# A change to a kernel

A Trainium2 kernel in raw Bass. Each change is traced through the code before it is run; then its result is given, and at the end why.

## The inputs

From the reference program:

~~~python
D_MODEL = 1024
BATCH = 1
SEQ = 512
DEPTH = 2
GRID_W = 64
CTX_LEN = 256
ATTN_HEADS = 4
ATTN_HEAD_DIM = 64
ATTN_V_DIM = 2 * ATTN_HEAD_DIM
ATTN_WIDTH = ATTN_HEADS * ATTN_V_DIM
QK_WIDTH = ATTN_HEADS * 2 * ATTN_HEAD_DIM
POOL_WINDOWS = (2, 4, 8, 16)
POOL_WIDTH = D_MODEL // 4
POOL_GROUP = POOL_WIDTH // len(POOL_WINDOWS)
CONV_WIDTH = D_MODEL // 4
CONV_KERNEL = 31
CONV_PAD = CONV_KERNEL // 2
MIX_WIDTH = ATTN_WIDTH + POOL_WIDTH + CONV_WIDTH
IN_WIDTH = 2 * QK_WIDTH + ATTN_WIDTH + POOL_WIDTH + 2 * CONV_WIDTH
SPLITS = (QK_WIDTH, 2 * QK_WIDTH, 2 * QK_WIDTH + ATTN_WIDTH,
          2 * QK_WIDTH + ATTN_WIDTH + POOL_WIDTH,
          2 * QK_WIDTH + ATTN_WIDTH + POOL_WIDTH + CONV_WIDTH)
FFN_HIDDEN = ((8 * D_MODEL + 3 * 256 - 1) // (3 * 256)) * 256
ROPE_THETA = 10000.0
EPS = 1e-6
BLOCK_Q = 128
DEPTH_2 = 1
V_HEAD_DIM = 128
QK_NOPE_DIM = 128
QK_ROPE_DIM = 64
Q_LORA_RANK = 256
KV_LORA_RANK = 256
MLA_HEADS = D_MODEL // (2 * V_HEAD_DIM)
def setup_inputs(seed=0):
    out = dict(first_inputs(seed))
    for name, value in second_inputs(seed + 1).items():
        if name != "x":
            out[name + "_2"] = value
    return out
def setup_inputs(seed=0):
    import zlib
    import numpy as np
    out = dict(_drawn_inputs(seed))
    spreads = {}
    factors = {'b_mod': 3.061,
     'norm1_g': 8.0,
     'q_norm_g': 8.0,
     'k_norm_g': 8.0,
     'lambda_q1': 6.71,
     'lambda_k1': 8.0,
     'lambda_q2': 27.064,
     'lambda_k2': 2.846,
     'subln_g': 46.277,
     'pool_scale': 8.0,
     'conv_dw_b': 64.0,
     'conv_ln_g': 64.0,
     'conv_ln_b': 64.0,
     'norm2_g': 6.446,
     'ctx_2': 6.376,
     'c_ctx_2': 2.701,
     'b_mod_2': 2.929,
     'g_norm_mix_2': 4.187,
     'g_norm_ffn_2': 16.298,
     'g_q_norm_2': 24.841,
     'w_uq_2': 3.503,
     'g_kv_norm_2': 24.499,
     'lb_fwd_2': 8.0,
     'lb_bwd_2': 8.0,
     'g_hgrn_norm_2': 44.445}
    for name, (base, spread) in spreads.items():
        noise = np.random.default_rng([zlib.crc32(name.encode()), seed]).standard_normal(out[name].shape)
        drawn = base * np.exp(spread * noise) if base else spread * noise
        out[name] = __import__('jax').numpy.asarray(drawn.astype(out[name].dtype))
    for name, factor in factors.items():
        out[name] = (out[name] * factor).astype(out[name].dtype)
    return out
~~~

## The kernel

This version passes the check below. Parts that the changes do not touch are left out, as marked.

~~~python
import math
from contextlib import ExitStack
import numpy as np
import concourse.bass as bass
from concourse import mybir
F32 = mybir.dt.float32
F32R = mybir.dt.float32r
I32 = mybir.dt.int32
ALU = mybir.AluOpType
ACT = mybir.ActivationFunctionType
AXX = mybir.AxisListType.X
P = 128
D = 1024
KD = D // P
LAT, CTX = 512, 256
TOK = LAT + CTX
GRID_W = 64
EPS = 1e-6
THETA = 10000.0
HEADS = 4
DH = 64
# ... lines 22 to 32 left out
CHUNK = 64
NCH = TOK // CHUNK
NCH_LAT = LAT // CHUNK
# ... lines 36 to 40 left out
C_ID, C_ONE, C_BLK, C_SWA, C_SWB, C_MF, C_MB, C_INVI, C_INVE, C_EPS, C_N = (
    0, 128, 256, 384, 512, 640, 768, 896, 898, 930, 932)
def constants():
# ... lines 44 to 50 left out
    same = i[:, None] // CHUNK == i[None] // CHUNK
    c[:, C_MF:C_MF + P] = same & (i[:, None] <= i[None])
    c[:, C_MB:C_MB + P] = same & (i[:, None] >= i[None])
    for t in range(2):
        for half in range(2):
            w = WINDOWS[2 * t + half]
            rows = slice(64 * half, 64 * half + 64)
            c[rows, C_INVI + t] = np.float32(1.0 / w)
            left = [min(w, j + w - w // 2) for j in range(WPAD)]
            right = [min(w, WPAD - j + w // 2) for j in range(WPAD)]
            c[rows, C_INVE + 16 * t:C_INVE + 16 * t + 16] = (w / np.array(left + right)).astype(np.float32)
# ... lines 62 to 64 left out
    row, col = (tok // GRID_W).astype(np.float32), (tok % GRID_W).astype(np.float32)
    freq = (THETA ** (-np.arange(0, 32, 2, dtype=np.float32) / 32)).astype(np.float32)
    ang = np.concatenate([row[:, None] * freq, col[:, None] * freq], 1).astype(np.float32).T
# ... lines 68 to 87 left out
def program(nc, a, out, layers=3):
# ... lines 89 to 100 left out
    for l in range(3):
        us = []
        for h in range(HEADS):
            if l == 2:
                us += [dict(h=h, q=q * P, i=q, last=q == 3, k0=0, nk=TOK, g0=0, gw=LAT) for q in range(4)]
                continue
            us += [dict(h=h, q=q * P, i=q % 2, last=q % 2 == 1, k0=0, nk=TOK, g0=q // 2 * 2 * P, gw=2 * P)
                   for q in range(4)]
            if l == 0:
                us += [dict(h=h, q=LAT + q * P, i=q, last=q == 1, k0=LAT, nk=CTX, g0=LAT, gw=CTX) for q in range(2)]
# ... lines 111 to 158 left out
    with ctx:
# ... lines 160 to 163 left out
        const = sb("const", [P, C_N])
# ... lines 165 to 254 left out
        g_masked = mod_flat[:, HEADS * TOK:HEADS * TOK + 1024].rearrange("p (d s) -> p d s", d=2)
# ... lines 256 to 275 left out
        g_q2 = [spare_x(0), spare_x(2)]
        g_k = [halves(g_later(2 * TOK, LAT)), spare_x(3)]
# ... lines 278 to 282 left out
        def at_token(buffer, t, width):
            return buffer[:, t // half, t % half:t % half + width]
        ffn_sg = xg
        ffn_h = sq
        ps = ctx.enter_context(nc.psum_tensor("ps", [P, 4096], F32))
        ident = const[:, C_ID:C_ID + P]
        ones = const[:, C_ONE:C_ONE + P]
        eps = const[:, C_EPS:C_EPS + 1]
# ... lines 291 to 328 left out
        g_turned, g_a, g_kn, g_ds, g_am, g_s, g_o, g_saved = (sem("g_turned"), sem("g_a"), sem("g_kn"), sem("g_ds"),
                                                              sem("g_am"), sem("g_s"), sem("g_o"), sem("g_saved"))
# ... lines 331 to 355 left out
        def pair_out(copy, m, at):
# ... lines 357 to 359 left out
            else:
                ins = copy(modc[:, l % 2, 4 * p:4 * p + 4, 0:1], ps[:, at:at + 4].unsqueeze(2))
# ... lines 362 to 367 left out
        def pair_save(copy, n):
            if turned_pair(n):
                (l, p), first = pair_in_block[n], turn_columns(n, 0, 0) % 1024
# ... lines 371 to 373 left out
                frm = frm[:, :, first:first + 2 * chains * P].rearrange("p r (e c q) -> p r e c q", e=2, c=chains)
# ... lines 375 to 397 left out
        def _(sp):
            sp.dma_start(const[:, :], a["const"]).then_inc(const_in, 16)
# ... lines 400 to 407 left out
            def load_pair(m):
# ... lines 409 to 414 left out
                for ring in range(2):
                    cols = slice(512 * p + 256 * ring, 512 * p + 256 * ring + 256)
                    sp.dma_start(mod_w[:, ring, :].rearrange("p (k n) -> p k n", n=256),
                                 w_mod[l][:, cols].rearrange("(k p) n -> p k n", p=P)).then_inc(mod_landed, 16)
                cols = slice(512 * p, 512 * p + 512)
                sp.dma_start(mod_bias[0:1, :, :], b_mod[l][cols].rearrange("(o s n) -> o s n", o=1, s=2)
# ... lines 421 to 430 left out
            if layers > 2:
                late = load_after[base_ffn[0] + 36]
                assert late == [(2, 0)]
                del load_after[base_ffn[0] + 36]
                load_after[base_out[1] + 3] = late
# ... lines 436 to 446 left out
            def load_in(l, b):
# ... lines 448 to 455 left out
                for first, width in pieces:
                    src = w_in[l][:, first:first + width].rearrange("(k p) n -> p k n", p=P)
# ... lines 458 to 463 left out
            def load_cols(n, s, weights, cols, k):
                sp.wait_ge(lo_ready, n - 1)
                to = raw[:, s, 0:k * 256].rearrange("p (k n) -> p k n", n=256)
                src = weights[:, cols].rearrange("(k p) n -> p k n", p=P)
# ... lines 468 to 479 left out
            for l in range(layers):
# ... lines 481 to 499 left out
                for b in range(4):
                    load_cols(base_out[l] + b, b % 2, w_out[l], slice(256 * b, 256 * b + 256), KD)
# ... lines 502 to 517 left out
                for b_up, b_down, g0, g in ffn_blocks(l):
                    for i in range(g):
# ... lines 520 to 523 left out
                        cols = slice((g0 + i) * P, (g0 + i) * P + P)
                        for half, weights in ((0, w_gate[l]), (128, w_up[l])):
                            sp.dma_start(to[:, :, half:half + 128],
                                         weights[:, cols].rearrange("(k p) n -> p k n", p=P)
                                         ).then_inc(w_landed[s], 16)
                        load_pairs_after(n)
                    for b in range(4):
                        load_cols(b_down + b, b % 2, w_down[l][g0 * P:(g0 + g) * P, :], slice(256 * b, 256 * b + 256), g)
# ... lines 532 to 547 left out
        def token_columns(pe, at, square, tiles, first, last):
            for j in range(tiles):
                ins = pe.matmul(ps[:, at + j:at + j + 1], square[:, P * j:P * j + P], ones[:, 0:1],
                                start=first and j == 0, stop=last, skip_group_check=True)
# ... lines 552 to 556 left out
        def spread(engine, to, root, tiles):
            to, root = to.rearrange("p (j f) -> p j f", f=P), root.unsqueeze(2).to_broadcast([P, tiles, P])
# ... lines 559 to 572 left out
        def attention_pe(pe, l, scores, values):
            us, nc_ = units[l], comps[l]
            def score(u, c):
# ... lines 576 to 581 left out
                for k0, kw in pieces:
                    for j, (q, keys) in enumerate(terms):
                        ins = pe.matmul(ps[:, at + k0:at + k0 + kw], q, keys(v["k0"] + k0, kw),
                                        start=(j == 0), stop=(j == len(terms) - 1))
                ins.then_inc(at_s, 1)
            def turn(u, step):
# ... lines 588 to 593 left out
                first, end = turn_steps(us[u])[step]
                for k in range(first, end):
                    at = TURN_AT + P * (k - first)
                    ins = pe.transpose(ps[:, at:at + P], probs[:, u % 2, 0, P * k:P * k + P], ident)
                ins.then_inc(at_t, 1)
            def times_v(u):
# ... lines 600 to 606 left out
                for k in range(nk):
                    ins = pe.matmul(ps[:, PV_AT:PV_AT + gw], values(us[u]["k0"] // P + k, us[u]["h"]), probs_t[:, k, 0:gw],
# ... lines 609 to 624 left out
        def attention_act(act, l, output, saved=None):
# ... lines 626 to 635 left out
            def copy_turned(u, step):
# ... lines 637 to 641 left out
                (first, end), i = turn_steps(us[u])[step], us[u]["i"]
                act.activation(probs_t[:, first:end, P * i:P * i + P],
                               ps[:, TURN_AT:TURN_AT + P * (end - first)].rearrange("p (k q) -> p k q", q=P), ACT.Copy
# ... lines 645 to 689 left out
        def q_hi(h, q0, q1):
            if h == 3:
                return swap_hi[:, 2 * TOK + q0:2 * TOK + q1] if q1 <= LAT else far_hi[:, 3 * TOK + q0 - LAT:3 * TOK + q1 - LAT]
            return (swap_hi, sq_hi[:, 0, :], far_hi)[h][:, q0:q1]
        def k_hi(h, k0, k1):
            base = (swap_hi[:, TOK:2 * TOK], sq_hi[:, 1, :], far_hi[:, TOK:2 * TOK], far_hi[:, 2 * TOK:3 * TOK])[h]
            return base[:, k0:k1]
# ... lines 697 to 715 left out
        def double_pe(pe, l, values, before_last):
            us = units[l]
            def score(u):
                v = us[u]
                h, q0 = v["h"], v["q"]
# ... lines 721 to 724 left out
                def product(c, j, k0, k1):
                    rows = slice(DH * c, DH * c + DH)
                    q = (qk_lo[:, h, q0:q0 + P] if j == 1 else q_hi(h, q0, q0 + P))[rows, :]
                    k = (qk_lo[:, 4 + h, k0:k1] if j == 2 else k_hi(h, k0, k1))[rows, :]
                    at = double_at(u, v, c) + k0 - v["k0"]
                    return pe.matmul(ps[:, at:at + k1 - k0], q, k, start=(j == 0), stop=(j == 2))
                if v["nk"] == TOK:
# ... lines 732 to 737 left out
                    pe.wait_ge(at_tail, 16 * l + 4 * h + q0 // P + 1)
# ... lines 739 to 745 left out
            def turn(u):
# ... lines 747 to 749 left out
                for step, (first, end) in enumerate(turn_steps(us[u])):
                    if step and pv_number(l, u):
                        pe.wait_ge(at_saved, pv_number(l, u))
                    for k in range(first, end):
# ... lines 754 to 756 left out
            def times_v(u):
# ... lines 758 to 763 left out
                for k in range(nk):
                    ins = pe.matmul(ps[:, PV2_AT:PV2_AT + 256], values(us[u]["k0"] // P + k, us[u]["h"]),
# ... lines 766 to 789 left out
        def double_act(act, l, output, saved, before_last, before_save):
# ... lines 791 to 802 left out
            def copy_turned(u):
# ... lines 804 to 807 left out
                for step, (first, end) in enumerate(turn_steps(us[u])):
                    act.wait_ge(at_t, turn_number(l, u) + step + 1)
                    act.activation(probs_t[:, first:end, to:to + P],
                                   ps[:, TURN_AT + P * first:TURN_AT + P * end].rearrange("p (k q) -> p k q", q=P), ACT.Copy
# ... lines 812 to 819 left out
            def first():
# ... lines 821 to 840 left out
            return first, rest
# ... lines 842 to 885 left out
                if n < base_out[l]:
                    return KD * in_width(l, n - base_in[l])
                if n < base_ffn[l]:
                    return KD * 256
                for b_up, b_down, g0, g in ffn_blocks(l):
                    if n < b_down:
                        return KD * 256
                    if n < b_down + 4:
                        return g * 256
            return 0
        def norm_tokens(ni):
            return TOK if ni < 6 and ni % 2 == 0 else tok_all[min(ni // 2, 2)]
        def spans(width):
            return [(0, LAT), (LAT, CTX)] if width == TOK else [(0, LAT)]
        ORDER = [list(range(NCH_LAT, NCH)) + list(range(NCH_LAT)),
                 list(range(NCH - 1, NCH_LAT - 1, -1)) + list(range(NCH_LAT - 1, -1, -1))]
        STATE = [5, 6, 7, 0, 1, 2, 3, 4, 5, 6, 7]
        KEYS_AT, A_AT, O_AT = 1536, 2560, 3584
        def state_at(c):
            place = {8: 0, 9: 0, 10: 1, 11: 1, 0: 2, 1: 2, 2: 3, 3: 3}
            if c in place:
                return 1536 + 512 * (c % 2) + P * place[c]
            return {4: 3072, 6: 3200, 5: 2560, 7: 2688}[c]
        def first_piece(b):
            return sum(LAST_PIECES[:b])
        def piece_at(j):
            return 512 * (j % 3)
        NORM_SUMS_AT, WIDE_AT, Q_AT, ROPE_AT, K_SWAP_AT, Q_SWAP_AT = 3072, 512, (0, 1536, 2048, 2560), (3072, 3584), 2048, (0, 1536)
        def last_layer_pe(pe, products, block_ready, views):
            def project(b, weave):
                n, w = base_in[2] + b, in_width(2, b)
                wh, wl = views(n % 2, KD, w)
                early = [t[:, 0:early_floats(n)].rearrange("p (k n) -> p k n", n=w) for t in (early_hi, early_lo)]
                pe.wait_ge(lo_ready, n + 1)
                tiles = w // P
                for i in range(LAST_PIECES[b]):
                    j = first_piece(b) + i
                    pe.wait_ge(in_free, j - 2)
                    for t in (range(tiles) if i == tiles else [i]):
                        at, t0, tw = piece_at(j), 0, LAT
                        if i == tiles:
                            at, t0, tw = at + CTX * t, LAT, CTX
                        for k in range(KD):
                            if (i, k) in weave and (i < tiles or t == 0):
                                weave[i, k]()
                            is_early = n in early_blocks and (k + 1) * w <= EARLY
                            for r, (part, v) in enumerate(((0, h_hi), (0, h_lo), (1, h_hi))):
                                weight = (early[part] if is_early else (wh, wl)[part])[:, k, P * t:P * t + P]
                                ins = pe.matmul(ps[:, at:at + tw], weight, v[:, k, t0:t0 + tw],
                                                start=(k == 0 and r == 0), stop=(k == KD - 1 and r == 2))
                    if i + 1 < LAST_PIECES[b]:
                        ins.then_inc(in_tile, 1)
                ins.then_inc(gemm_done, 1)
            def project_values(b, weave):
                n = base_in[2] + b
                wh, wl = views(n % 2, KD, 256)
                pe.wait_ge(lo_ready, n + 1)
                for t in range(TOK // P):
                    j = first_piece(b) + t // 2
                    if t % 2 == 0:
                        pe.wait_ge(in_free, j - 2)
                    if t in weave:
                        weave[t]()
                    at = piece_at(j) + 256 * (t % 2)
                    for k in range(KD):
                        for i, (w, v) in enumerate(((wh, h_hi), (wh, h_lo), (wl, h_hi))):
                            ins = pe.matmul(ps[:, at:at + 256], v[:, k, P * t:P * t + P], w[:, k, :],
                                            start=(k == 0 and i == 0), stop=(k == KD - 1 and i == 2))
                    if t in (1, 3):
                        ins.then_inc(in_tile, 1)
                ins.then_inc(gemm_done, 1)
            def keys(e):
                h, d = e // 2, e % 2
                pe.wait_ge(g_kl, e + 1)
                if e >= 1:
                    pe.wait_ge(g_kn, e)
                for t in range(TOK // P):
                    ins = pe.transpose(ps[:, KEYS_AT + P * t:KEYS_AT + P * t + P], g_l[d][:, P * t:P * t + P], ident)
                ins.then_inc(g_turned, 1)
                pe.wait_ge(g_qk, e + 1)
# ... lines 966 to 979 stand in the diff
                pe.wait_ge(g_kn, e + 1)
                pe.wait_ge(g_am, e + 1)
                pe.wait_ge(in_free, first_piece(4 * (h // 2) + 3) + 3)
                if e >= 1:
                    pe.wait_ge(g_s, e)
                for c in ORDER[d][:-1]:
                    rows = slice(CHUNK * (c % 2), CHUNK * (c % 2) + CHUNK)
                    ins = pe.matmul(ps[:, state_at(c):state_at(c) + P], g_n[rows, P * (c // 2):P * (c // 2) + P],
                                    v_h[rows, c // 2, P * h:P * h + P], start=True, stop=True)
                ins.then_inc(g_ds, 1)
                if d == 0 and h >= 1:
                    pe.wait_ge(g_saved, h)
                for t in range(LAT // P):
                    pe.matmul(ps[:, O_AT + P * t:O_AT + P * t + P], v_h[:, t, P * h:P * h + P],
                              g_masked[:, d, P * t:P * t + P], start=(d == 0 and t == 0), stop=False,
                              skip_group_check=True)
            def states(e):
                d = e % 2
                pe.wait_ge(g_s, e + 1)
                pe.wait_ge(g_q1q, e + 1)
                for j in range(3, 11):
                    c = ORDER[d][j + 1]
                    ins = pe.matmul(ps[:, O_AT + CHUNK * c:O_AT + CHUNK * c + CHUNK],
                                    g_state[:, P * STATE[j]:P * STATE[j] + P],
                                    at_token(g_q1[d], CHUNK * c, CHUNK), start=False, stop=(d == 1 and j == 10),
                                    skip_group_check=True)
                ins.then_inc(g_o, 1)
            def latent_sums():
                pe.wait_ge(l_sq, 3)
                for i, tiles in enumerate((LAT // P, TOK // P)):
                    for t in range(2):
                        ins = token_columns(pe, NORM_SUMS_AT + 4 * i, l_square[i][:, t, :], tiles, t == 0, t == 1)
                ins.then_inc(l_ss, 1)
            n = base_in[2]
            block_ready(n, n % 2, n // 2)
            products(n, KD, 256, spans(TOK), h_hi, h_lo, lambda k: pe.wait_ge(n_h, KD * 4 + k + 1), None, None,
                     lambda s, t, t0: 1024 + CTX * t if t0 else 512 * t)
            project(1, {})
            project(2, {})
            project_values(3, {4: lambda: keys(0)})
            for b in range(4, 10):
                e = b - 4
                if b == 7:
                    project_values(b, {1: lambda: chunks(e), 3: lambda: states(e), 5: lambda: keys(e + 1)})
                elif LAST_PIECES[b] == 3:
                    project(b, {(0, 3): lambda: chunks(e), (1, 4): lambda: states(e), (2, 2): lambda: keys(e + 1)})
                else:
                    project(b, {(0, 2): lambda: chunks(e), (1, 1): lambda: states(e), (1, 4): lambda: keys(e + 1)})
            def last_chunks():
                pe.wait_ge(l_std, 1)
                chunks(7)
            project(B_KPE, {(0, 1): lambda: chunks(6), (1, 3): lambda: states(6)})
            project(B_HG, {(0, 0): latent_sums, (0, 4): lambda: keys(7)})
            project(B_HG + 1, {(0, 4): last_chunks})
            project(B_HG + 2, {(0, 5): lambda: states(7)})
            pe.wait_ge(uq_in, 96)
            for h in range(HEADS):
                if h == 0:
                    pe.wait_ge(in_free, first_piece(14))
                for k in range(2):
                    ins = pe.matmul(ps[:, Q_AT[h]:Q_AT[h] + LAT], w_uq[:, k, P * h:P * h + P], cq[:, k, :],
                                    start=(k == 0), stop=(k == 1))
                ins.then_inc(l_up, 1)
            pe.wait_ge(l_spread, 1)
            turn_wide(pe, WIDE_AT, l_root, TOK // P).then_inc(l_wide, 1)
            pe.wait_ge(g_saved, HEADS)
            for j in range(2):
                for k in range(2):
                    cols = w_uq[:, k, 512 + P * j:512 + P * j + P]
                    ins = pe.matmul(ps[:, ROPE_AT[j]:ROPE_AT[j] + LAT], cols, cq[:, k, :], start=(k == 0), stop=(k == 1))
                ins.then_inc(l_up, 1)
            pe.wait_ge(l_taken, HEADS)
            for t0, tw in spans(TOK):
                ins = pe.matmul(ps[:, K_SWAP_AT + t0:K_SWAP_AT + t0 + tw], const[:, C_SWB:C_SWB + P], kpe[:, t0:t0 + tw],
                                start=True, stop=True)
            ins.then_inc(l_swap, 1)
            for j in range(2):
                pe.wait_ge(l_taken, 5 + j)
                ins = pe.matmul(ps[:, Q_SWAP_AT[j]:Q_SWAP_AT[j] + LAT], const[:, C_SWB:C_SWB + P], q_rope[:, j, :],
                                start=True, stop=True)
# ... lines 1060 to 1072 left out
            for t in range(TOK // P):
                pe.wait_ge(l_taken, 7 + t)
                for k in range(2):
                    cols = w_ukv[:, k, :].rearrange("p (h n) -> p h n", n=256)[:, :, P:256]
                    ins = pe.matmul(ps[:, 1024 * (t % 4):1024 * (t % 4) + 512], ckv[:, k, P * t:P * t + P], cols,
# ... lines 1078 to 1080 left out
            def scores(u, c):
                half = slice(64 * (u["h"] % 2), 64 * (u["h"] % 2) + 64)
                return [(q_nope[:, u["h"], u["q"]:u["q"] + P], lambda k0, kw: k_nope[:, u["h"], k0:k0 + kw]),
                        (q_rope[half, u["h"] // 2, u["q"]:u["q"] + P], lambda k0, kw: kpe[half, k0:k0 + kw])]
# ... lines 1085 to 1093 left out
        def last_layer_act(act, next_hi, split_hi):
# ... lines 1095 to 1137 left out
            def exponentials(e):
# ... lines 1139 to 1146 left out
                act.activation(g_q2[d], g_centred, ACT.Exp).then_inc(g_e2, 1)
                act.activation(g_k[d], g_centred, ACT.Exp, scale=-1.0).then_inc(g_e2, 1)
# ... lines 1149 to 1188 left out
            evacuate(B_HG + 1, 0)
            next_hi(base_in[2] + B_HG + 1)
            evacuate(B_HG + 2, 0)
            save_head(HEADS - 1)
            evacuate(B_HG + 2, 1)
            next_hi(base_in[2] + B_HG + 2)
            for h in range(HEADS):
                act.wait_ge(l_up, h + 1)
                act.activation(q_nope[:, h, :], ps[:, Q_AT[h]:Q_AT[h] + LAT], ACT.Copy, scale=q_scale).then_inc(l_taken, 1)
            for j in range(2):
                act.wait_ge(l_up, 5 + j)
                act.activation(q_rope[:, j, :], ps[:, ROPE_AT[j]:ROPE_AT[j] + LAT], ACT.Copy, scale=q_scale).then_inc(l_taken, 1)
            for h in range(HEADS):
                act.wait_ge(l_up, 9 + h)
                act.activation(k_nope[:, h, :], ps[:, 1024 * h:1024 * h + TOK], ACT.Copy).then_inc(l_taken, 1)
            for t in range(TOK // P):
                act.wait_ge(l_up, 13 + t)
                act.activation(v_l[:, t, :], ps[:, 1024 * (t % 4):1024 * (t % 4) + 512], ACT.Copy).then_inc(l_taken, 1)
            attention_act(act, 2, lambda u: o_mla[:, u["h"], :])
            act.wait_ge(g_saved, HEADS)
            for h in range(HEADS):
                act.activation(mix_sq[h], hq[:, h, :], ACT.Square).then_inc(m_sq, 1)
            act.wait_ge(at_saved, pv_base[2] + 4)
            for h in range(HEADS):
                act.activation(h_hi[:, h, 0:LAT], o_mla[:, h, :], ACT.Copy).then_inc(m_hi, 1)
            act.wait_ge(m_ss, 5)
            act.activation(n_root[:, 0:16], ps[:, SUM_AT:SUM_AT + 16], ACT.Sqrt, bias=eps, scale=1.0 / P).then_inc(m_std, 1)
            act.wait_ge(m_inv, 5)
            for h in range(HEADS):
                spread(act, mix_sq[h], n_root[:, 4 * h:4 * h + 4], 4).then_inc(m_spread, 1)
            for h in range(HEADS):
                act.wait_ge(m_f, h + 1)
                act.activation(h_hi[:, 4 + h, 0:LAT], mix_out[:, h % 2, :], ACT.Copy).then_inc(m_hi, 1)
        def last_layer_dve(dve, link):
            for d, r in enumerate((A_LBF, A_LBB)):
                ins = dve.tensor_tensor(lb[:, d, 1, :], col_a[:, r:r + 4], col_a[:, r + 4:r + 8], ALU.subtract)
            ins.then_inc(lb_diff, 1)
            dve.wait_ge(lb_ready, 1)
            link(dve.tensor_scalar(lb[:, :, 1, :], lb[:, :, 0, :], -1.0, 1.0, ALU.mult, ALU.add))
            def gates(i):
                d, g = i % 2, i // 2
                dve.wait_ge(in_free, first_piece(4 * g + d) + 3)
                for h in (2 * g, 2 * g + 1):
                    f = f_pair(d, g)[:, h % 2, :]
                    ins = dve.tensor_scalar(f, f, lb[:, d, 1, h:h + 1], lb[:, d, 0, h:h + 1], ALU.mult, ALU.add)
                link(ins)
                dve.tensor_scalar(k_pair(d, g), f_pair(d, g), -1.0, 1.0, ALU.mult, ALU.add).then_inc(g_f, 1)
            dve.wait_ge(mask_ready, 3)
            bcast = [P, NCH, CHUNK]
            chunks = g_sum.rearrange("p (c t) -> p c t", t=CHUNK)
            def gate_sums(e):
                h, d = e // 2, e % 2
                lf = f_pair(d, h // 2)[:, h % 2, :]
                ref, end = ((CHUNK // 2 - 1, CHUNK - 1), (CHUNK // 2, 0))[d]
                dve.wait_ge(g_lf, 2 * (h // 2) + d + 1)
                if e:
                    dve.wait_ge(g_tl, e)
                    dve.wait_ge(g_el, e)
                if d == 0:
                    ins = dve.tensor_tensor_scan(g_sum, g_mask, lf, 0.0, ALU.mult, ALU.add)
                else:
                    ins = dve.tensor_tensor_scan(g_sum[:, ::-1], g_mask, lf[:, ::-1], 0.0, ALU.mult, ALU.add)
                link(ins)
                dve.tensor_copy(g_last, chunks[:, :, end:end + 1].squeeze(2)).then_inc(g_b, 1)
                link(dve.tensor_copy(g_ref, chunks[:, :, ref:ref + 1].squeeze(2)))
                centred = g_centred.rearrange("p a (c t) -> p a c t", t=CHUNK)
                per = half // CHUNK
                for a in range(2):
                    ins = dve.tensor_tensor(centred[:, a, :, :], chunks[:, per * a:per * a + per, :],
                                            g_ref[:, per * a:per * a + per].unsqueeze(2).to_broadcast([P, per, CHUNK]), ALU.subtract)
                ins.then_inc(g_t, 1)
            def scale_keys(e):
                h, d = e // 2, e % 2
                k = k_pair(d, h // 2)[:, h % 2, :]
                dve.wait_ge(g_e2, 2 * e + 2)
                dve.tensor_tensor(g_k[d], g_k[d], k[:, 0:LAT].rearrange("p (a t) -> p a t", t=half), ALU.mult).then_inc(g_qk, 1)
                dve.wait_ge(g_el, e + 1)
                dve.tensor_tensor(g_l[d], g_l[d], k, ALU.mult).then_inc(g_kl, 1)
            def mask_scores(e):
                d = e % 2
# ... lines 1269 to 1281 stand in the diff
                if e >= 1:
                    dve.wait_ge(g_o, e)
                for j, c in enumerate(ORDER[d][:-1]):
                    to = g_state[:, P * STATE[j]:P * STATE[j] + P]
                    ds = ps[:, state_at(c):state_at(c) + P]
                    if j == 0:
                        ins = dve.tensor_copy(to, ds)
                    else:
                        frm = g_state[:, P * STATE[j - 1]:P * STATE[j - 1] + P]
                        ins = dve.scalar_tensor_tensor(to, frm, g_decay[d][:, c:c + 1], ds, ALU.mult, ALU.add)
                    if j < 10:
                        link(ins)
                ins.then_inc(g_s, 1)
            gates(0)
            gates(1)
            for e in range(-1, ED):
                if e + 1 < ED:
                    gate_sums(e + 1)
                if e >= 0:
                    chain(e)
                if e + 1 < ED:
                    scale_keys(e + 1)
                    if e in (1, 2):
                        gates(e + 1)
                    mask_scores(e + 1)
            dve.wait_ge(l_std, 1)
            link(dve.reciprocal(n_root[:, 0:10], n_root[:, 0:10]))
            spread(dve, l_root, n_root[:, 4:10], TOK // P).then_inc(l_spread, 1)
            dve.wait_ge(l_wide, 1)
            for t in range(2):
                ins = dve.tensor_tensor(ckv[:, t, :], ckv[:, t, :], ps[:, WIDE_AT:WIDE_AT + TOK], ALU.mult)
            ins.then_inc(l_norm, 1)
            dve.wait_ge(rot_in, 32)
            dve.wait_ge(l_swap, 1)
            dve.tensor_tensor(l_tmp[:, 0:TOK], ps[:, K_SWAP_AT:K_SWAP_AT + TOK], rot[:, 1, :], ALU.mult).then_inc(l_norm, 1)
            link(dve.tensor_tensor(kpe[:, :], kpe[:, :], rot[:, 0, :], ALU.mult))
            dve.tensor_tensor(kpe[:, :], kpe[:, :], l_tmp[:, 0:TOK], ALU.add).then_inc(l_norm, 1)
            for j in range(2):
                dve.wait_ge(l_up, 7 + j)
                dve.wait_ge(l_norm, 3)
                link(dve.tensor_tensor(l_tmp[:, 0:LAT], ps[:, Q_SWAP_AT[j]:Q_SWAP_AT[j] + LAT], rot[:, 1, 0:LAT], ALU.mult))
                link(dve.tensor_tensor(q_rope[:, j, :], q_rope[:, j, :], rot[:, 0, 0:LAT], ALU.mult))
                ins = dve.tensor_tensor(q_rope[:, j, :], q_rope[:, j, :], l_tmp[:, 0:LAT], ALU.add)
                ins.then_inc(l_turned, 1)
                dve.wait_ge(l_turned, j + 1)
            attention_dve(dve, 2, link, None)
            dve.wait_ge(m_std, 5)
            dve.reciprocal(n_root[:, 0:16], n_root[:, 0:16]).then_inc(m_inv, 1)
            for h in range(HEADS):
                dve.wait_ge(m_hi, 16 + h + 1)
                dve.tensor_tensor(h_lo[:, h, 0:LAT], o_mla[:, h, :], h_hi[:, h, 0:LAT].bitcast(F32), ALU.subtract
                                  ).then_inc(m_lo, 1)
            for h in range(HEADS):
                dve.wait_ge(m_turned, 8 + h + 1)
                dve.scalar_tensor_tensor(hq[:, h, :], hq[:, h, :], col_a[:, A_GHN:A_GHN + 1], ps[:, 512 * h:512 * h + LAT],
                                         ALU.mult, ALU.mult).then_inc(m_o, 1)
            for h in range(HEADS):
                dve.wait_ge(m_o, 8 + HEADS)
                if h >= 2:
                    dve.wait_ge(m_lo, 16 + 4 + h - 1)
                dve.tensor_tensor(mix_out[:, h % 2, :], hq[:, h, :], hg[:, h, :], ALU.mult).then_inc(m_f, 1)
                dve.wait_ge(m_hi, 16 + 5 + h)
                dve.tensor_tensor(h_lo[:, 4 + h, 0:LAT], mix_out[:, h % 2, :], h_hi[:, 4 + h, 0:LAT].bitcast(F32), ALU.subtract
                                  ).then_inc(m_lo, 1)
        @block.gpsimd
        def _(pool):
            def split_early_lo(n):
                some = early_floats(n)
                if some < block_floats(n):
                    pool.wait_ge(early_hi_ready, early_number(n))
                else:
                    pool.wait_ge(hi_ready, n + 1)
                for at in range(0, some, PIECE):
                    end = min(some, at + PIECE)
                    ins = pool.tensor_tensor(early_lo[:, at:end], raw[:, n % 2, at:end], early_hi[:, at:end].bitcast(F32),
                                             ALU.subtract)
                if some == block_floats(n):
                    ins.then_inc(lo_ready, 1)
            def split_lo(n, s, floats):
                if n in early_blocks:
# ... lines 1362 to 1380 left out
            for l in range(layers):
# ... lines 1382 to 1391 left out
                if l == 2:
                    pool.wait_ge(p_rot, 8)
                    link(pool.memset(g_mask, 1.0))
                    pool.memset(g_mask.rearrange("p (c t) -> p c t", t=CHUNK)[:, :, 0:1], 0.0).then_inc(mask_ready, 1)
                    pool.wait_ge(mod_saved, pairs_saved(pair_order[-1]))
                    for d in range(2):
                        pool.memset(g_masked[:, d, :], 0.0).then_inc(mask_ready, 1)
                def gate_products(e):
# ... lines 1400 to 1404 left out
                    pool.tensor_tensor(g_tail.rearrange("p (c t) -> p c t", t=CHUNK),
                                       g_last.unsqueeze(2).to_broadcast([P, NCH, CHUNK]),
                                       g_sum.rearrange("p (c t) -> p c t", t=CHUNK), ALU.subtract).then_inc(g_tl, 1)
                    pool.wait_ge(g_e2, 2 * e + 1)
                    pool.wait_ge(in_free, first_piece(4 * (h // 2) + 2) + 2)
                    pool.tensor_tensor(g_q2[d], g_q2[d], q, ALU.mult).then_inc(g_q2q, 1)
                    pool.tensor_tensor(g_q1[d], g_q1[d], q, ALU.mult).then_inc(g_q1q, 1)
                def windows(t):
# ... lines 1413 to 1424 left out
                    for win, rows in ((win_a, slice(0, 64)), (win_b, slice(64, 128))):
                        for first, length in ((POOL_LAT, LAT), (POOL_CTX, CTX))[:len(parts[l])]:
                            for side, at in ((0, first), (8, first + length - WPAD)):
                                edge = win[rows, at:at + WPAD]
                                fac = const[rows, C_INVE + 16 * t + side:C_INVE + 16 * t + side + WPAD]
                                link(pool.tensor_tensor(edge, edge, fac, ALU.mult))
                    link(pool.tensor_copy(win_b[0:64, :], win_a[0:64, :]))
                    share = const[:, C_INVI + t:C_INVI + t + 1]
                    for first, length in ((POOL_LAT, LAT), (POOL_CTX, CTX))[:len(parts[l])]:
                        inner = slice(first, first + length)
                        link(pool.tensor_tensor(win_b[:, inner], win_b[:, inner], share.to_broadcast([P, length]), ALU.mult))
# ... lines 1436 to 1461 left out
        def _(act):
# ... lines 1463 to 1521 left out
            rows = [("norm1_g", A_N1, 16), ("norm2_g", A_N2, 16), ("subln_g", A_SUB, 2), ("pool_scale", A_PS, 4),
# ... lines 1523 to 1526 left out
            for name, r, k in rows:
# ... lines 1528 to 1544 left out
            for l in range(layers):
# ... lines 1546 to 1555 left out
                else:
# ... lines 1557 to 1559 left out
                    def roots(j):
# ... lines 1561 to 1563 left out
                        act.activation(qk_root[:, 2 * j:2 * j + 2, 0:tiles, :],
                                       ps[:, at:at + 4 * tiles].rearrange("p (t j c) -> p t j c", t=2, c=2), ACT.Sqrt,
                                       bias=const[:, C_EPS + 1:C_EPS + 2] if j < 2 else eps,
                                       scale=1.0 if j < 2 else 1.0 / DH).then_inc(p_std, 1)
                    def spread_root(i):
# ... lines 1569 to 1571 left out
                        act.activation(qk_sq[:, i % 2, :].rearrange("p (j c d) -> p j c d", c=2, d=DH),
                                       qk_root[:, i, :, :].unsqueeze(3).to_broadcast([P, TOK // P, 2, DH]), ACT.Copy
# ... lines 1574 to 1594 left out
                    def root_of_heads(first, end, number):
                        act.wait_ge(m_arg, 2 * l + number)
                        root = n_root[:, tiles * first:tiles * end]
# ... lines 1598 to 1714 left out
        def _(dve):
# ... lines 1716 to 1742 left out
            def norm(ni, gain, mods_needed):
                T = norm_tokens(ni)
                l, which = ni // 2, ni % 2
                if ni < 6:
                    dve.wait_ge(mod_saved, mods_needed)
                    c = len(spans(T))
                    link(dve.scalar_tensor_tensor(gscale[:, :, 0:c], modc[:, l % 2, 24 * which + 8:24 * which + 16, 0:c], 1.0,
                                                  col_a[:, gain:gain + KD].unsqueeze(2).to_broadcast([P, KD, c]),
# ... lines 1751 to 1755 left out
                dve.tensor_copy(n_wide[:, 0:tiles, :], n_root[:, 0:tiles].unsqueeze(2).to_broadcast([P, tiles, P])
# ... lines 1757 to 1780 left out
            def pair_steps(m, lo, hi):
# ... lines 1782 to 1785 left out
                for step in range(lo, hi):
                    part = 1 - step % 2 if both else 0
                    tile = step // chains
                    w, to = mod_w[:, :, 256 * tile:256 * tile + 256], mod_part(slice(0, 2), part, both)
# ... lines 1790 to 1847 left out
            for l in range(layers):
# ... lines 1849 to 1852 left out
                else:
# ... lines 1854 to 1865 left out
                    def rotate(j):
                        dve.wait_ge(p_swap[j % 2], 32 * (2 * l + j // 2 + 1))
                        other, tiles = qk_swap[:, j % 2, :, :], qk[:, 2 * j:2 * j + 2, 0:LAT]
                        dve.tensor_tensor(other, other, rot[:, 1:2, 0:LAT].to_broadcast([P, 2, LAT]), ALU.mult)
                        link(dve.tensor_tensor(tiles, tiles, rot[:, 0:1, 0:LAT].to_broadcast([P, 2, LAT]), ALU.mult))
# ... lines 1871 to 1939 left out
                    def head_args(first, end, number, at):
                        dve.wait_ge(m_ss, 2 * l + number)
                        cols = slice(tiles * first, tiles * end)
                        dve.tensor_tensor(n_root[:, cols], sums_eps[:, cols], ps[:, at:at + tiles * (end - first)], ALU.add
                                          ).then_inc(m_arg, 1)
                    def head_inverse(first, end, number):
                        dve.wait_ge(m_std, 2 * l + number)
                        root = n_root[:, tiles * first:tiles * end]
# ... lines 1948 to 2030 left out
        def _(pe):
# ... lines 2032 to 2094 left out
            def products(n, k_tiles, width, sp_, hi, lo, k_ready=None, then=None, order=None, place_at=None, ni=None,
# ... lines 2096 to 2099 left out
                early = [t[:, 0:early_floats(n)].rearrange("p (k n) -> p k n", n=width) for t in (early_hi, early_lo)]
                def weight(part, k, cols):
                    if n in early_blocks and (k + 1) * width <= EARLY:
                        return early[part][:, k, cols]
                    return (wh, wl)[part][:, k, cols]
                def step(t, at_k, k):
                    cols = slice(t * P, min(width, t * P + P))
                    m = cols.stop - cols.start
                    for j, (part, v) in enumerate(((0, hi), (0, lo), (1, hi))):
                        for t0, tw in sp_:
                            at = place_at(s, t, t0) if place_at else 2048 * s + 1024 * t + t0
                            shared = bool(k_ready and place_at and t and t0)
                            ins = pe.matmul(ps[0:m, at:at + tw], weight(part, k, cols),
# ... lines 2113 to 2137 left out
            def products_nat(s, width, tiles, first, between=None, among=None):
                wh, wl = views(s, KD, width)
                for t in range(tiles):
                    rows = slice(t * P, t * P + P)
                    for k in range(KD):
                        for j, (w, v) in enumerate(((wh, h_hi), (wh, h_lo), (wl, h_hi))):
                            ins = pe.matmul(ps[:, first + width * t:first + width * (t + 1)], v[:, k, rows],
# ... lines 2145 to 2173 left out
            for l in range(layers):
# ... lines 2175 to 2178 left out
                else:
                    def head_sum(j, number):
# ... lines 2181 to 2195 left out
                        ins = pe.matmul(ps[:, to:to + 2], qk_ring[j][:, t, P * k:P * k + P],
                                        const[:, C_BLK:C_BLK + P:DH], start=True, stop=True)
                        if number == 2 * tiles - 1:
                            ins.then_inc(p_ss, 1)
                    def query_sums(j):
                        def among(t, k):
                            if (t, k) >= (0, 4):
                                first = KD * t + k - 4
                                head_sum(j, first)
                                if (t, k) == (1, 6):
                                    head_sum(j, first + 1)
# ... lines 2207 to 2218 left out
                    def over(lhs, src, at, t0, tw, first=True, last=True):
                        return pe.matmul(ps[:, at:at + tw], lhs, src(t0, tw), start=first, stop=last)
# ... lines 2221 to 2364 left out
def kernel(**inputs):
# ... lines 2366 to 2370 left out
    for name, table in zip(("const", "rot_a", "rot_b"), constants()):
# ... lines 2372 to 2379 left out
~~~

## The check

Each version is built for the chip and then run in the instruction-level simulator with its race detector on. The run must end, and the outputs must be finite and agree with the reference within bounds. A version can fail by a data race, a semaphore race, a deadlock, NaN or inf, wrong values, a read of memory that it has not written, or a refusal by the build. The simulator fills memory that was never written with NaN and refuses most reads of bytes that still belong to an earlier tile.

## Change 1, to the kernel above

~~~diff
--- before.py
+++ after.py
@@ -966,14 +966,9 @@
                 pe.wait_ge(g_q2q, e + 1)
                 if e >= 1:
                     pe.wait_ge(g_am, e)
-                mid = CHUNK // 2
-                early, late = (0, mid) if d == 0 else (mid, 0)
-                for c in range(NCH_LAT):
-                    row, at = CHUNK * (c % 2), A_AT + CHUNK * (c // 2)
-                    for q0, k0, kw in ((late, 0, CHUNK), (early, early, mid)):
-                        ins = pe.matmul(ps[row + k0:row + k0 + kw, at + q0:at + q0 + mid],
-                                        at_token(g_k[d], CHUNK * c + k0, kw), at_token(g_q2[d], CHUNK * c + q0, mid),
-                                        start=True, stop=True)
+                for t in range(LAT // P):
+                    ins = pe.matmul(ps[:, A_AT + P * t:A_AT + P * t + P], at_token(g_k[d], P * t, P), at_token(g_q2[d], P * t, P),
+                                    start=True, stop=True)
                 ins.then_inc(g_a, 1)
             def chunks(e):
                 h, d = e // 2, e % 2
@@ -1269,13 +1264,10 @@
                 dve.wait_ge(g_a, e + 1)
                 if e >= 2:
                     dve.wait_ge(g_o, e - 1)
-                for hf in range(2):
-                    rows, cols = slice(CHUNK * hf, CHUNK * hf + CHUNK), slice(CHUNK * hf, CHUNK * hf + CHUNK)
-                    at = (C_MF, C_MB)[d] + CHUNK * hf
-                    mask = const[rows, at:at + CHUNK].bitcast(I32).unsqueeze(1).to_broadcast([CHUNK, 4, CHUNK])
-                    ins = dve.copy_predicated(g_masked[rows, d, :].rearrange("p (t s) -> p t s", s=P)[:, :, cols], mask,
-                                              ps[rows, A_AT:A_AT + 256].rearrange("p (t s) -> p t s", s=CHUNK))
-                ins.then_inc(g_am, 1)
+                at = (C_MF, C_MB)[d]
+                mask = const[:, at:at + P].bitcast(I32).unsqueeze(1).to_broadcast([P, LAT // P, P])
+                dve.copy_predicated(g_masked[:, d, :].rearrange("p (t s) -> p t s", s=P), mask,
+                                    ps[:, A_AT:A_AT + LAT].rearrange("p (t s) -> p t s", s=P)).then_inc(g_am, 1)
             def chain(e):
                 d = e % 2
                 dve.wait_ge(g_ds, e + 1)
~~~

### Trace

1. The hunks, in order.
- Hunk 1 (`keys(e)`, PE): sixteen matmuls become four. The old code gave each chunk one matmul for late queries against all 64 keys and one for early queries against the early 32 keys. The new one is a 128x128 product per `t`, written to `ps[:, A_AT + P*t : +P]`. It touches `g_k[d]`, `g_q2[d]`, PSUM from 2560, and `g_a`.
- Hunk 2 (`mask_scores(e)`, DVE): two half-row `copy_predicated` of 256 columns become one of 128 rows by 512 columns. It touches `const` masks, `g_masked[:, d, :]`, PSUM 2560 to 3071, and `g_am`.

2. Operand shapes. `at_token` returns `buffer[:, t // half, t % half:t % half + width]`. In `gate_sums`, `per = half // CHUNK` and two values of `a` cover the centred tokens. With LAT = 512 that gives half = 256 and per = 4. The calls use tokens 0, 128, 256 and 384, giving (0, 0:128), (0, 128:256), (1, 0:128) and (1, 128:256). None crosses a half. The stationary operand is [128 channels, 128 keys] and the moving one is [128 channels, 128 queries], so the output is [key, query] over 128 partitions. Each output is 128 fp32 columns inside the bank 2560 to 3071. These are legal.

3. Does the new layout match its consumer? Old packing: chunk c at rows 64*(c%2), columns 2560 + 64*(c//2). New: tile t at 2560 + 128t, with chunk 2t in the upper left and 2t+1 in the lower right. The new copy views `ps[:, A_AT:A_AT + LAT]` as four groups of 128 and `g_masked[:, d, :]` likewise, so tile t goes to tile t. `chunks` then reads `g_masked[:, d, P*t:P*t+P]` against `v_h[:, t, ...]`. The indices agree.

4. Does the full mask select the same elements? `c[:, C_MF:C_MF + P] = same & (i[:, None] <= i[None])` is zero outside the two diagonal 64-blocks and holds key <= query inside them. `C_MB` holds key >= query. The old slices were those same diagonal blocks. Unselected positions keep the zeros from `pool.memset(g_masked[:, d, :], 0.0)`, ordered by `dve.wait_ge(mask_ready, 3)`: one increment for `g_mask` and two for `g_masked`. The mask is an I32 view of 1.0 or 0.0. One PSUM input with masks and output in SBUF respects the single-PSUM-input limit.

5. PSUM overlap. The new columns are 2816 to 3071.
- `piece_at` is 0, 512 or 1024, ending by 1536.
- `KEYS_AT` spans 1536 to 2303.
- `state_at` gives 1536 to 2047 for even c in the table and 2048 to 2559 for odd c in it. Chunks 5 and 7 have 2560 and 2688, ending at 2816; chunks 4 and 6 have 3072 and 3200.
- O is at 3584.

Nothing in the printed weave uses the added columns until `Q_AT[3]` = 2560 to 3071. That write follows `states(7)`, which waits `g_s` at 8, and `chunks(7)`, which waits `g_am` at 8. Writers from earlier layers are partly in omitted lines; the same bank was already entered here.

6. Reuse of 2560 to 2815 across e. For e = 0, `chunks(0)` waits `g_am` at 1, so states 5 and 7 overwrite A only after the mask read. For e = 1, `keys(1)` waits `g_kl` at 2. That increment comes from `scale_keys(1)`, which the DVE issues after `chain(0)`. Issue order alone is not enough, but `g_kl`'s multiply is itself a later completion on the DVE, whose queue the Trainium skill's PSUM page states is strict FIFO. The old A also lay in exactly 2560 to 2815, so this edge keeps its footprint. For e = 7, `keys(7)` waits `g_am` at 7 and the same chain applies. A bank conflict between `keys` and `chain` reads is excluded by the same edge.

7. Semaphores. `g_a` still gets one increment, on the last matmul, and matmuls complete in order by the TensorE page. `g_am` gets one increment on one copy; formerly it was on the second of two. The waits `g_a >= e+1` and `g_am >= e+1` keep their counts. No wait was removed. The start flags clear bits over bank 5, where no open accumulation group lives, and each product is closed.

8. What does the full product compute that the old one did not? For d = 0, `late` is queries 32..63 and `early` is 0..31. The old pair for early queries used only keys 0..31. So early queries against late keys were never multiplied, nor were different chunks of a tile. Can those products exceed fp32?

9. Magnitudes. `g_centred` is the running sum of log f minus its value at `ref` = 31 for d = 0. `g_q2` = exp(centred) times q, and `g_k` = exp(-centred) times k. The sum falls with the token, so for token 0 centred is positive by the decay of 31 steps, and for token 63 it is negative by 32 steps. An early query carries exp(+S1) and a late key exp(+S2), and their product carries exp(S1+S2) over 63 steps. In the kept blocks this never happens: late query with early key has two small factors, and the same-side pairs cancel to at most about one on the causal side. On the noncausal elements of the same-side blocks the product is at most exp of one half's decay. So the kept matmuls need S < 88 per half; the new quadrant needs S1+S2 < 88.

10. How large is S? f = lb + (1-lb)*gate, from `gates`. `lb_fwd_2` and `lb_bwd_2` are multiplied by 8, so some lower bounds sit near 0 and the bound on f disappears there. `g_norm_mix_2` is multiplied by 4.187, which enlarges the gate inputs. If these have spread about 4, a mean -log f near 1.8 follows for channels with small lb: about 58 over 32 steps, finite, and about 115 over 63 steps, over 88. The gate weights and log f lines are not printed, so this is an estimate. With 128 channels, 4 heads, 8 chunks and both directions, the extreme channel counts, not the mean. Cross-chunk pairs in a tile give the same sort of sum.

11. Does the mask close it? Overflowed elements have mask 0, so `copy_predicated` does not put them in `g_masked`, and the output could stay finite. But the matmul itself writes inf into PSUM, or NaN where signed q gives inf minus inf, and the DVE then reads those elements as its data operand. That is a non-finite value on the way. Nothing in the printed lines clamps `g_q2` or `g_k`. As to speed, the old split streamed 16*32 = 512 columns, the same as 4*128, so it saved no columns; its one evident effect is to leave the exploding quadrant uncomputed.

12. Weighing. Layout, masks, banks and semaphores close. The remaining hazard is overflow of early query times late key (and the cross-chunk pairs) in `pe.matmul(ps[:, A_AT + P * t...` . It depends on decay sizes not fully shown, but the input factors point toward them. The forecast is that inf or NaN arises in the score tile before masking; a pass remains possible if decays stay below 88 or masked values go unnoticed.

Verdict before the run: it produces NaN or inf (chance of passing: 36 in 100).

### Result

The version produced NaN or inf.

~~~text
NonfiniteError: ps has 245 nonfinite elements, 0.37384033203125%
~~~

## Trying a fix

Steps 8 to 11 found it: early queries times late keys overflow. The message's 245 nonfinite elements in ps, 0.37384 percent of 128 by 512, fit the masked copy's read. The repair must skip those products, yet leave their PSUM positions finite for the full-width read.

~~~diff
--- before.py
+++ after.py
@@ -967,7 +967,18 @@
                 if e >= 1:
                     pe.wait_ge(g_am, e)
+                if e == 0:
+                    pe.matmul(ps[:, A_AT:A_AT + LAT], ident, const[:, 0:LAT], start=True, stop=True)
+                mid = CHUNK // 2
+                early, late = (0, mid) if d == 0 else (mid, 0)
                 for t in range(LAT // P):
-                    ins = pe.matmul(ps[:, A_AT + P * t:A_AT + P * t + P], at_token(g_k[d], P * t, P), at_token(g_q2[d], P * t, P),
-                                    start=True, stop=True)
+                    to = ps[:, A_AT + P * t:A_AT + P * t + P].rearrange("p (c s) -> p c s", s=CHUNK)
+                    queries = at_token(g_q2[d], P * t, P).rearrange("p (c s) -> p c s", s=CHUNK)
+                    pe.matmul(to[:, :, late:late + mid], at_token(g_k[d], P * t, P), queries[:, :, late:late + mid],
+                              start=True, stop=True)
+                    for c in (2 * t, 2 * t + 1):
+                        row, token = CHUNK * (c % 2) + early, CHUNK * c + early
+                        ins = pe.matmul(ps[row:row + mid, A_AT + token:A_AT + token + mid],
+                                        at_token(g_k[d], token, mid), at_token(g_q2[d], token, mid),
+                                        start=True, stop=True)
                 ins.then_inc(g_a, 1)
             def chunks(e):
~~~

Late queries carry factors of at most about one, so all 128 keys stay in the old range; early queries meet only early keys of their own chunk. The constant product once fills all 512 columns, so the positions of the skipped products hold finite constants or older finite results. Twelve products per unit keep the tile layout and the single copy, and g_a still counts one. The new risks are the strided three-dimensional matmul output and bank hand-over in unprinted lines. Chance of passing: 83 in 100.

The patched version passed the check.

The run confirms that the products fit the check; it was not run on a chip. The patch cures the overflow and keeps the tile layout and single masked copy, but gives up the four-product form. It leaves out early queries against late keys and also early queries against every key of the tile's other chunk. The two runs do not tell which of these pairs overflowed, so "early queries times late keys" does not by itself name all that the patch removed. "Twelve products per unit" holds for `e` from 1; at `e == 0` the filler makes thirteen. Whether the filler was needed is unproven: it had no run alone, and earlier writers of those columns and part of `const`'s filling stand in left-out lines.

## Why change 1 failed

A matrix product multiplies every stationary column with every moving column, so under this check two factors that are each finite must also give a finite product in every quadrant that a later instruction reads, wanted or not. The rule comes from the code's arithmetic and the message.

Before the change, early queries were multiplied only with early keys of their own chunk. The four new products multiplied them with all 128 keys of the tile, and some of these products overflowed in the columns that the masked copy reads.

On a chip (not run) the mask is zero at these elements and the copy takes only selected ones; later matmuls there use `start=True`. So likely only the checker objects.

The trace in hindsight. The forecast was right. Steps 8 and 9 decided it: the old split left early query times late key out. Step 11 correctly saw that the mask drops these values yet the read meets them. Its "one evident effect" is too narrow: the old split also left out the products between the two chunks of a tile and packed the scores into 256 columns instead of 512. Step 6 has a slip without effect: at e = 0 the state product of chunk 7 is not written, because `ORDER[d][:-1]` drops it, so only chunk 5 overwrites A. Step 10 has one slip: "about 115 over 63 steps" is 113 at its own 1.8 per step, still above 88. Its decay sizes, spread and lower bounds rested on left-out lines and were a guess; the runs settle that overflow occurs and that the patched version avoids it, not those sizes. The doubt whether masked values go unnoticed is settled: they were noticed.

To carry over. When a change merges split matmuls of factors like exp(x) and exp(-x) around a reference point, check the largest product in each newly computed quadrant against fp32. A later mask that discards the value does not satisfy this check if the masked copy still reads it.
